# A change to a kernel

A Trainium2 kernel in Tile. Each change is traced through the code before it is run; then its result is given, and at the end why.

## The inputs

From the reference program:

~~~python
D_MODEL = 1024
BATCH = 1
SEQ = 512
DEPTH = 2
CTX_LEN = 256
GRID_W = 64
N_EVEN = (DEPTH + 1) // 2
N_ODD = DEPTH // 2
EPS = 1e-6
RET_HEADS = 4
RET_HEAD_DIM = D_MODEL // 8
RET_W = RET_HEADS * RET_HEAD_DIM
RET_CHUNK = 128
ROPE_BASE = 10000.0
ROPE_PAIRS = (RET_HEAD_DIM // 8, 3 * RET_HEAD_DIM // 16, 3 * RET_HEAD_DIM // 16)
CONV_CH = D_MODEL // 2
CONV_K = 31
EVEN_IN = 4 * RET_W + 2 * CONV_CH
EVEN_MIX = RET_W + CONV_CH
POOL_CH = D_MODEL // 2
POOL_WINDOWS = (2, 4, 8, 16)
POOL_GROUPS = len(POOL_WINDOWS)
POOL_GC = POOL_CH // POOL_GROUPS
SG_CH = D_MODEL // 2
SG_GROUPS = 4
SG_GC = SG_CH // SG_GROUPS
SG_CHUNK = 128
ODD_IN = POOL_CH + 2 * SG_CH
ODD_MIX = POOL_CH + SG_CH
D_FF = ((8 * D_MODEL // 3 + 255) // 256) * 256
kernel_name = 'hybrid_retention_conformer_pool_gmlp_prefix_dit'
_first_inputs = setup_inputs
_narrow_inputs = setup_inputs
~~~

The reference program's inputs, by name, type and shape:

~~~text
x: float32 [1, 512, 1024]
c: float32 [1, 1024]
ctx: float32 [1, 256, 1024]
c_ctx: float32 [1024]
ada_w: float32 [2, 1024, 6144]
ada_b: float32 [2, 6144]
norm_w: float32 [2, 2, 1024]
even_w_in: float32 [1, 1024, 3072]
even_w_out: float32 [1, 1024, 1024]
ret_decay_logit: float32 [1, 2, 4]
conv_dw_w: float32 [1, 31, 512]
conv_ln_w: float32 [1, 512]
conv_ln_b: float32 [1, 512]
odd_w_in: float32 [1, 1024, 1536]
odd_w_out: float32 [1, 1024, 1024]
pool_w: float32 [1, 4, 128, 128]
pool_scale: float32 [1, 512]
sg_ln_w: float32 [1, 512]
sg_ln_b: float32 [1, 512]
sg_w: float32 [1, 4, 128, 128]
sg_b: float32 [1, 4, 128]
ffn_w_gate: float32 [2, 1024, 2816]
ffn_w_up: float32 [2, 1024, 2816]
ffn_w_down: float32 [2, 2816, 1024]
final_norm_w: float32 [1024]
~~~

## The kernel

This version passes the check below. Parts that the changes do not touch are left out, as marked.

~~~python
from contextlib import ExitStack
import numpy as np
import concourse.bass as bass
import concourse.tile as tile
from concourse import mybir
from concourse._compat import with_exitstack
F32 = mybir.dt.float32
F32R = mybir.dt.float32r
BF16 = mybir.dt.bfloat16
AF = mybir.ActivationFunctionType
ALU = mybir.AluOpType
P = 128
D = 1024
KD = 8
T = 512
C = 256
NH = 4
CONV_K = 31
DFF = 2816
EPS = 1e-6
WINDOWS = (2, 4, 8, 16)
GRID_W = 64
# ... lines 23 to 29 stand in the diff
Q_AT = (5, 6, 6, 7)
Q_REST = (0.1, 0.1, 0.2, 0.2)
G_AT = (12.0, 17.0, 22.0, 27.0)
CTX_AT = (30.0, 34.0) + tuple(43.0 + 1.8 * i for i in range(8))
# ... lines 34 to 40 stand in the diff
AR_BUFS = 3
ADA_AHEAD = 6
PUT_DMA = range(4, 8)
WAYS = ((19, None), (20, "slots"), (21, "slots"), (22, "f"), (23, None))
R0_AT = 4.0
PREP_D = ((0, 1), (0, 4), (1, 4))
N0 = 5
PREP = 0.6
ADA_AT = 3
BANKS_G = 6
WAY_V = ("slots", "slots", None, None)
WAY_F = ("extra", None, "slots", None)
PREP_V = ((1, 6),)
PREP_F = ((1, 6),)
PREPARED = 3
AT_ONCE = 4
LATE = 2
SIDE = 5
SIDE_FIRST = 1
SIDE_EACH = 2
SIDE_STEP = 3.5
LATE_STEP = 2
COLD = 3.0
# ... lines 64 to 72 stand in the diff
V_CLW = 136
V_CLB = 140
V_PSC = 144
V_CW = 148
V_N = 272
K_ID = 0
K_EDGE = 128
K_LW = 154
K_N = 160
def edge_cols():
    cols = []
    for w in WINDOWS:
        left = w // 2
# ... lines 86 to 125 left out
class Plan:
    INTO = {"PE": 0.29, "DVE": 0.13, "ACT": 0.13, "POOL": 0.2, "DMA": 1.4}
    def __init__(self):
# ... lines 129 to 131 left out
        self.filler = []
        self.lead = 0.3
        self.table = None
        self.before = {}
    def begin(self):
# ... lines 137 to 141 left out
        self.read = {}
        self.begun = set()
# ... lines 144 to 155 left out
    def run(self, eng, us, ins, out):
# ... lines 157 to 168 left out
        self.begun.add(out.name)
        for i in ins:
            self.read[i.name] = end
    def at(self, when, step):
        self.agenda.append((when, step))
        self.agenda.sort(key=lambda e: e[0])
    def poll(self):
        self.inside = True
        while self.agenda and self.agenda[0][0] <= self.now:
            self.agenda.pop(0)[1]()
        while self.filler and self.free["DVE"] <= self.now + self.lead:
            self.filler.pop(0)[1]()
# ... lines 181 to 185 left out
    def until(self, done):
        n = 0
        while not done():
# ... lines 189 to 191 left out
    def spawn(self, steps):
        def step():
            wait = next(steps, None)
# ... lines 195 to 199 left out
    def main(self, start, out):
        if self.on and not self.inside:
            b = self.before.get(out.name) if out is not None else None
            if b in self.begun:
# ... lines 204 to 210 left out
def trunk_kernel(ctx: ExitStack, tc: tile.TileContext, A, out: bass.AP):
    nc = tc.nc
    const = ctx.enter_context(tc.tile_pool(name="const", bufs=1))
    xres = ctx.enter_context(tc.tile_pool(name="xres", bufs=1))
    wraw = ctx.enter_context(tc.tile_pool(name="wraw", bufs=4))
    whl = ctx.enter_context(tc.tile_pool(name="whl", bufs=5))
    act = ctx.enter_context(tc.tile_pool(name="act", bufs=ACT_SLOTS))
# ... lines 218 to 227 left out
    def bank(kind="g"):
        b = banks[kind].pop(0)
        banks[kind].append(b)
        t = psum.tile([P, 512], F32, name=nm("p" + kind), tag=f"p{b}")
        plan.before[t.name], held[b] = held[b], t.name
        return t
    def by_use(bs):
        return sorted(bs, key=lambda b: plan.read.get(held[b], 1e9 if held[b] in plan.begun else 0.0))
# ... lines 236 to 244 left out
        def f(**kw):
            latest[0] = op(**kw).ins
            us = fixed + kw["in0"].free_size() / 945
            dve[0] += us
            plan.run("DVE", us, [v for n, v in kw.items() if hasattr(v, "free_size") and n != "out"], kw["out"])
        return f
    def pooled(op):
        def f(**kw):
            op(**kw)
            us = 0.35 if "in0" in kw and "in1" not in kw else 0.3 + 0.165 * kw["out"].free_size()
            plan.run("POOL", us, [v for n, v in kw.items() if hasattr(v, "free_size") and n != "out"], kw["out"])
# ... lines 256 to 271 left out
        nc.tensor.matmul(ps, L, R, start=start, stop=stop)
# ... lines 273 to 280 left out
    STT = noted(nc.vector.scalar_tensor_tensor, 0.12)
    GTS = pooled(nc.gpsimd.tensor_scalar)
    GTT = pooled(nc.gpsimd.tensor_tensor)
    vec = const.tile([P, V_N], F32, name="vec")
    kst = const.tile([P, K_N], F32, name="kst")
    lgz = const.tile([P, 8], F32, name="lgz")
    nc.scalar.dma_start(out=lgz, in_=A["ret_decay_logit"].partition_broadcast(P))
    ident = kst[:, K_ID:K_ID + P]
    ones = const.tile([P, P], F32, name="ones")
    nc.vector.memset(ones, 1.0)
    mhalf = const.tile([P, 4], F32, name="mhalf")
    nc.vector.memset(mhalf, -0.5)
    eps = const.tile([P, 1], F32, name="eps")
# ... lines 294 to 300 stand in the diff
        nc.sync.dma_start(out=x, in_=A["xT"][k * P:(k + 1) * P, :])
        xT.append(x)
    nc.sync.dma_start(out=kst, in_=A["kst"])
    cbx = const.tile([P, D], F32, name="cbx")
    filler = []
    pace = {"rate": 0.0, "due": 0.0, "place": False, "lead": LEAD}
    def place(piece):
        at = latest[0]
        if pace["place"]:
            with tc.issue_after(at):
                piece()
        else:
            piece()
        latest[0] = at
    agenda = []
    def tick(us):
# ... lines 317 to 319 left out
        while agenda and agenda[0][0] <= pe[0]:
            agenda.pop(0)[1]()
        if pace["rate"] is None:
            dve[0] = max(dve[0], pe[0] - 0.3)
            while filler and dve[0] + filler[0][0] <= pe[0] + pace["lead"]:
                place(filler.pop(0)[1])
        elif filler:
            pace["due"] += us * pace["rate"]
            while filler and pace["due"] >= filler[0][0]:
                cost, piece = filler.pop(0)
                pace["due"] -= cost
                place(piece)
        else:
            pace["due"] = 0.0
    def at(when, *steps):
        agenda.extend(zip(when, steps))
        agenda.sort(key=lambda e: e[0])
    def flush():
        while agenda:
            agenda.pop(0)[1]()
    def drain(keep=0):
        while len(filler) > keep:
            place(filler.pop(0)[1])
    def low_part(lo, src, hi, name):
        def steps():
# ... lines 345 to 355 left out
        if plan.on:
            plan.spawn(steps())
        else:
            list(steps())
    def split_w(raw, cols, name, pool=None):
        hi = (pool or whl).tile([P, 1024], F32R, name=nm("wh"), tag="wh")
        lo = (pool or whl).tile([P, 1024], F32R, name=nm("wl"), tag="wl")
        ACT(out=hi[:, :cols], in_=raw, func=AF.Copy)
        low_part(lo[:, :cols], raw, hi[:, :cols], name)
        return hi, lo
    def load_w(w, k0, kn, c0, cn, name=None):
        per = 1024 // cn
        res = []
        with tc.high_priority(offset=AHEAD):
            for a in range(0, kn, per):
                n = min(kn - a, per)
                raw = wraw.tile([P, 1024], F32, name=nm("raw"), tag="raw")
                r0 = (k0 + a) * P
                nc.sync.dma_start(out=raw[:, :n * cn].rearrange("p (k c) -> p k c", c=cn),
                                  in_=w[r0:r0 + n * P, c0:c0 + cn].rearrange("(k p) c -> p k c", p=P))
                with ExitStack() as behind:
                    for ins in gate:
                        behind.enter_context(tc.issue_after(ins))
                    hi, lo = split_w(raw[:, :n * cn], n * cn, name)
                for k in range(n):
                    s = slice(k * cn, (k + 1) * cn)
# ... lines 382 to 384 left out
    def feeder(order):
        raw = []
        W = {o[3]: [] for o in order}
        todo = list(order)
        def fetch():
            if len(raw) < len(order):
                w, r0, c0 = order[len(raw)][:3]
                r = wraw.tile([P, 1024], F32, name=nm("raw"), tag="raw")
                with tc.high_priority(offset=AHEAD):
                    nc.sync.dma_start(out=r.rearrange("p (k c) -> p k c", c=512),
                                      in_=w[r0:r0 + 2 * P, c0:c0 + 512].rearrange("(k p) c -> p k c", p=P))
                raw.append(r)
        def prepare():
            n = len(order) - len(todo)
            name, way = todo.pop(0)[3:]
            if way == "slots":
                W[name] += [split(raw[n][:, :T], name='f'), split(raw[n][:, T:], name='f')]
            else:
# ... lines 403 to 405 left out
                hi, lo = split_w(raw[n], 1024, way, pool)
# ... lines 407 to 409 left out
    def mm1(ps, L, R, first, last):
        MM(ps, L, R, start=first, stop=last)
# ... lines 412 to 418 left out
    def mm3(ps, L, R, first, last):
        (lh, ll), (rh, rl) = L, R
        MM(ps, lh, rl, start=first, stop=False)
        MM(ps, lh, rh, start=False, stop=False)
        MM(ps, ll, rh, start=False, stop=last)
# ... lines 424 to 426 left out
    def paired(tiles, operands, after=lambda k: None):
        for a in range(0, len(tiles), 2):
            ps = [bank() for _ in range(2)]
# ... lines 430 to 435 left out
    def gemm(w, kn, c0, ntile, rhs, evac, k0=0, name=None):
        cn = ntile * P
        per = 1024 // cn
        ps = [bank() for _ in range(ntile)]
        for ka in range(0, kn, per):
            kb = min(kn, ka + per)
            W = load_w(w, k0 + ka, kb - ka, c0, cn, name)
            for i in range(ntile):
                for k in range(ka, kb):
                    hi, lo = W[k - ka]
                    s = slice(i * P, (i + 1) * P)
                    mm3(ps[i], (hi[:, s], lo[:, s]), rhs[k], k == 0, k == kn - 1)
        for i in range(ntile):
            evac(i, ps[i])
    def gemm_acc(w, k0, kn, rhs, gate, name=None):
        for half in range(2):
            def ev(i, ps):
                d = half * 4 + i
                STT(out=xT[d], in0=ps, scalar=gate[:, d:d + 1], in1=xT[d], op0=ALU.mult, op1=ALU.add)
            gemm(w, kn, half * 512, 4, rhs, ev, k0, name)
    def rstd_diag(ss, mean_scale):
        n = ss.shape[1]
        nt = n // P
        p4 = bank("m")
        for j in range(nt):
            MM(p4[:, j:j + 1], ss[:, j * P:(j + 1) * P], ones[:, 0:1], start=True, stop=True)
        v = sm(4, "v")[:, :nt]
        TS(out=v, in0=p4[:, :nt], scalar1=mean_scale, scalar2=EPS, op0=ALU.mult, op1=ALU.add)
        r = sm(4, "r")
        GTT(out=r[:, :nt], in0=v, in1=mhalf[:, :nt], op=ALU.pow)
        dg = slot()
        for j in range(nt):
# ... lines 468 to 473 left out
    def sumsq(tiles):
        n = tiles[0].shape[1]
        sums = []
        for t in tiles:
            q = slot()[:, :n]
            ACT(out=q, in_=t, func=AF.Square)
            if len(sums) == 2:
                TT(out=q, in0=sums.pop(0), in1=q, op=ALU.add)
# ... lines 482 to 484 left out
    def norm_half(c, sums, scales, h, ready):
# ... lines 486 to 489 left out
        nt = n // P
        for j in range(nt):
            MM(p4[:, j:j + 1], total[:, j * P:(j + 1) * P], ones[:, 0:1], start=True, stop=True)
        yield [p4[:, :nt]]
        v = sm(4, "v")[:, :nt]
        TS(out=v, in0=p4[:, :nt], scalar1=1.0 / D, scalar2=EPS, op0=ALU.mult, op1=ALU.add)
        r = sm(4, "r")
        GTT(out=r[:, :nt], in0=v, in1=mhalf[:, :nt], op=ALU.pow)
        yield [r[:, :nt]]
        a, s = scales()
        dg = slot()[:, :n]
        for j in range(nt):
# ... lines 502 to 506 left out
        def sub():
            k, kw = late.pop(0)
            STT(**kw)
            ready.append(k)
        for k in range(KD):
# ... lines 512 to 514 left out
            STT(out=t, in0=xT[k][:, c], scalar=a[:, k:k + 1], in1=pb, op0=ALU.mult, op1=ALU.mult)
# ... lines 516 to 526 left out
    def residuals(last, finish, prep=(), at_once=AT_ONCE, end=False):
# ... lines 528 to 530 left out
        def residual(d, i, ps, put, sums):
            yield [ps]
            put()
# ... lines 534 to 544 left out
            if switch[0]:
                ACT(out=first, in_=q[:, :4], func=switch.pop())
# ... lines 547 to 553 left out
            if sums:
                TT(out=q, in0=sums.pop(), in1=q, op=ALU.add)
# ... lines 556 to 559 left out
        for i, c in enumerate(HALVES):
            sums = []
            d = 0
            while d < KD:
                m = at_once if i == d == 0 else 1
                for j, (ps, put) in enumerate(last(range(d, d + m), c)):
                    plan.spawn(residual(d + j, i, ps, put, sums))
                    for _ in range(prep.count((i, d + j))):
# ... lines 568 to 571 left out
    def bridge(last, scales, head, prepare, prep, at_once=AT_ONCE):
        h = [(slot(F32R), slot(F32R)) for _ in range(KD)]
        ready = [[], []]
        prepare_next[0] = prepare
        residuals(last, lambda i, sums: norm_half(HALVES[i], sums, scales, h, ready[i]), prep, at_once)
        for i, c in enumerate(HALVES):
# ... lines 578 to 580 left out
    def put_of(d, ps, c, gate):
        return lambda: STT(out=xT[d][:, c], in0=ps, scalar=gate[:, d:d + 1], in1=xT[d][:, c],
                           op0=ALU.mult, op1=ALU.add)
    def last_of(W, rhs, gate):
        def last(ds, c):
            ps = [bank()[:, :256] for _ in ds]
# ... lines 587 to 590 left out
        return last
    def cross(W, rhs, gate, order, scales, head, prep, func, end=lambda: None):
        drain()
        V, fetch, prepare = feeder(order)
        for _ in order:
            fetch()
        for _ in range(PREPARED):
# ... lines 598 to 607 left out
    def gate_half(W, sg):
        def head(c, h):
            ps = [bank() for _ in range(4)]
            late = LATE if c.start else 0
            for k in range(KD):
                yield k
                for i in range(4):
                    for j in range(k + 1) if i == 3 and k == late else (k,) if i < 3 or k > late else ():
                        mm3(ps[i][:, :256], cols_of(W[j], i), (h[j][0][:, c], h[j][1][:, c]), j == 0, j == KD - 1)
            for i in range(4):
                ACT(out=sg[i][:, c], in_=ps[i][:, :256], func=AF.Silu)
        return head
    def scale_vec(scale, l, i):
        a = const.tile([P, KD], F32, name=nm("av"))
        o = V_NORM + (2 * l + i) * 8
        STT(out=a, in0=scale, scalar=1.0, in1=vec[:, o:o + 8], op0=ALU.add, op1=ALU.mult)
# ... lines 624 to 631 stand in the diff
        mods[(l, m)] = md
        def piece(d):
            def f():
                raw = araw[0].tile([P, D], F32, name=nm("ar"), tag="ar", bufs=AR_BUFS)
                r0 = m * D + d * P
                nc.sync.dma_start(out=raw, in_=A["ada_wT"][l, r0:r0 + P, :])
                row_dot(raw, cbx, acc[:, d:d + 1])
                if d == KD - 1:
                    o = V_ADAB + 48 * l + 8 * m
                    TT(out=md, in0=acc, in1=vec[:, o:o + 8], op=ALU.add)
            return f
        return [(1.2, piece(d)) for d in range(KD)]
    def ada_row(pool, which):
        raw = pool.tile([P, D], F32, name=nm("ar"), tag="ar")
        todo = [(l, m, d) for l, m in which for d in range(KD)]
        accs = {}
        for l, m in which:
            accs[(l, m)] = const.tile([P, KD], F32, name=nm("acc"))
            mods[(l, m)] = const.tile([P, KD], F32, name=nm("mod"))
        def load(n):
            if n < len(todo):
                l, m, d = todo[n]
                nc.sync.dma_start(out=raw, in_=A["ada_wT"][l, m * D + d * P:m * D + (d + 1) * P, :])
        def piece(n, l, m, d):
            def f():
                row_dot(raw, cbx, accs[(l, m)][:, d:d + 1])
                load(n + 1)
                if d == KD - 1:
                    o = V_ADAB + 48 * l + 8 * m
                    TT(out=mods[(l, m)], in0=accs[(l, m)], in1=vec[:, o:o + 8], op=ALU.add)
            return f
        return lambda: load(0), [(1.2, piece(n, *t)) for n, t in enumerate(todo)]
    def ada_ahead(which, n_ar):
        accs = {m: const.tile([P, KD, 2], F32, name=nm("acc")) for m in which}
        raws = {}
        todo = [(m, d) for m in which for d in range(KD)]
        for m in which:
            mods[(0, m)] = const.tile([P, KD], F32, name=nm("mod"))
        def load():
            if len(raws) == len(todo):
                return
            m, d = todo[len(raws)]
            w = A["ada_wT"][0, m * D + d * P:m * D + (d + 1) * P, :]
            if len(raws) < n_ar:
                raw = araw[0].tile([P, D], F32, name=nm("ar"), tag="ar", bufs=AR_BUFS)
                nc.sync.dma_start(out=raw, in_=w)
                raws[(m, d)] = raw[:, :T], raw[:, T:]
            else:
                raws[(m, d)] = slot(), slot()
                for i, raw in enumerate(raws[(m, d)]):
                    nc.sync.dma_start(out=raw, in_=w[:, i * T:(i + 1) * T])
        def piece(m, d, i):
            def f():
                row_dot(raws[(m, d)][i], cbx[:, i * T:(i + 1) * T], accs[m][:, d, i:i + 1])
                if i:
                    load()
                if i and d == KD - 1:
                    acc = accs[m]
                    TT(out=mods[(0, m)], in0=acc[:, :, 0], in1=acc[:, :, 1], op=ALU.add)
                    o = V_ADAB + 8 * m
                    TT(out=mods[(0, m)], in0=mods[(0, m)], in1=vec[:, o:o + 8], op=ALU.add)
            return f
# ... lines 694 to 699 stand in the diff
                if k < HOLD:
                    raw = pool.tile([P, D], F32, name=nm("ar"), tag="ar", bufs=START_BUFS)
                else:
                    raw = whl.tile([P, D], F32, name=nm("ar"), tag=("wh", "wl")[m])
                r0 = m * D + k * P
                nc.sync.dma_start(out=raw, in_=A["ada_wT"][0, r0:r0 + P, :])
                raws.append(raw)
            return raws
        crow = []
        for i in range(2):
            cr = pool.tile([P, D], F32, name=nm("ar"), tag="ar", bufs=START_BUFS)
            nc.gpsimd.dma_start(out=cr[0:1, :], in_=A["c2"][i:i + 1, :])
            crow.append(cr)
        raws = []
        wrs = []
        def load_wr(k):
            wr = wraw.tile([P, D], F32, name=nm("raw"), tag="raw")
            nc.sync.dma_start(out=wr, in_=w_in[k * P:(k + 1) * P, 2048:3072])
            wrs.append(wr)
        cacc = const.tile([P, 2, KD], F32, name="cacc")
        acol = const.tile([P, KD], F32, name="acol")
        xacc = const.tile([P, 2, KD], F32, name="xacc")
        adab = vec[:, V_ADAB:V_ADAB + 16].rearrange("p (m d) -> p m d", m=2)
        cbc = pool.tile([P, D], F32, name="cbc")
        hx = []
        def warm(n, rhs):
            ps = bank()
            for _ in range(n):
# ... lines 728 to 734 left out
        def dots(k, m):
            row_dot(raws[k][m], cbx, xacc[:, m, k:k + 1], last=False)
        def cols(k):
            TT(out=xacc[:, :, k:k + 1], in0=xacc[:, :, k:k + 1], in1=adab[:, :, k:k + 1], op=ALU.add)
            STT(out=acol[:, k:k + 1], in0=xacc[:, 1, k:k + 1], scalar=1.0, in1=vec[:, V_NORM + k:V_NORM + k + 1],
# ... lines 740 to 752 left out
        def q_load():
            wr = wraw.tile([P, 1024], F32, name=nm("raw"), tag="raw")
            r0 = 2 * len(q_raw) * P
            nc.sync.dma_start(out=wr.rearrange("p (k c) -> p k c", c=512),
                              in_=w_in[r0:r0 + 2 * P, 0:512].rearrange("(k p) c -> p k c", p=P))
# ... lines 758 to 764 left out
        lg = const.tile([P, 8], F32, name="lg")
# ... lines 766 to 771 left out
        for k in range(KD):
# ... lines 773 to 775 left out
            if len(sums) == 2:
                TT(out=q, in0=sums.pop(0), in1=q, op=ALU.add)
            sums.append(q)
            if k == 0:
# ... lines 780 to 796 left out
                nlg = const.tile([P, 8], F32, name="nlg")
# ... lines 798 to 808 left out
        TS(out=v, in0=p4[:, :4], scalar1=1.0 / D, scalar2=EPS, op0=ALU.mult, op1=ALU.add)
# ... lines 810 to 826 left out
        ps = [bank() for _ in range(8)]
        ps = ps[4:] + ps[:4]
        for k in range(KD):
# ... lines 830 to 833 left out
            else:
                W = [(wh[0], lo_of(wrs[k][:, :T], wh[0]))]
            t = slot()
            if k == 0:
                STT(out=t, in0=xT[k], scalar=acol[:, k:k + 1], in1=pb, op0=ALU.mult, op1=ALU.mult)
# ... lines 839 to 844 left out
            if k:
                W = [(wh[0], lo_of(wrs[k][:, :T], wh[0]))]
# ... lines 847 to 854 left out
            if k == 0:
                tl = slot(F32R)
                STT(out=tl, in0=t, scalar=xacc[:, 0, k:k + 1], in1=th.bitcast(F32), op0=ALU.add, op1=ALU.subtract)
                hx.append((th, tl))
            else:
                hx.append((th, lo_of(t, th)))
            if k == 0:
                dots(1, 0)
            for i in (4, 5, 6, 7, 0, 1, 2, 3):
                hi, lo = W[i // 4]
                s = slice((i % 4) * P, (i % 4 + 1) * P)
                mm3(ps[i], (hi[:, s], lo[:, s]), hx[k], k == 0, k == KD - 1)
# ... lines 867 to 871 left out
            for _ in range(Q_AT.count(k)):
# ... lines 873 to 877 left out
        for _ in range(N0):
            ctx_cols.pop(0)[1]()
# ... lines 880 to 888 left out
        return hx, us, ctx_cols, cacc, lg, nlg, Wq
    def even_mix(dpool, hx, us, ctx_cols, cacc, lg, nlg, Wq):
# ... lines 891 to 896 left out
        order = [(w_in, 2 * b * P, c0, name, name) for c0, name in ((1536, "g"), (512, "k"), (1024, "v")) for b in range(4)]
        order += [(w_out, 2 * (b + o) * P, c0, name, name)
                  for o, name in ((0, "r"), (2, "c")) for c0 in (0, 512) for b in range(2)]
# ... lines 900 to 903 left out
        for _ in range(2):
# ... lines 905 to 916 left out
        def tap(i, n):
            def f():
                j = order_j[n]
                wcol = cwc[:, i * CONV_K + j:i * CONV_K + j + 1]
                o, src = span(j)
                if n == 0:
                    cv[i] = slot()
                    ACT(out=cv[i], in_=us[i], func=AF.Copy, scale=wcol)
                else:
                    STT(out=cv[i][:, o], in0=us[i][:, src], scalar=wcol, in1=cv[i][:, o], op0=ALU.mult, op1=ALU.add)
            return f
        rope_x = [slot() for _ in range(2)]
# ... lines 929 to 947 left out
        filler.extend(ctx_cols)
        taps = [(0.65, tap(i, j)) for j in range(CONV_K) for i in range(1, 4)]
        late = [(0.65, tap(0, j)) for j in range(CONV_K - SIDE)]
        for n, piece in enumerate(late):
            taps.insert(LATE_STEP * n, piece)
        for n, piece in enumerate(ada(0, 2)):
            taps.insert(20 + n * (ADA_AT + 1), piece)
        filler.extend(taps)
# ... lines 956 to 965 left out
        def ctx_diag():
            cdg.append(rstd_diag(css[0], 1.0 / D))
# ... lines 968 to 971 left out
        ac = const.tile([P, KD], F32, name="ac")
        def ctx_mod(k):
            if k == 0:
                STT(out=ac, in0=cacc[:, 1, :], scalar=1.0, in1=vec[:, V_NORM:V_NORM + 8], op0=ALU.add, op1=ALU.mult)
# ... lines 976 to 984 left out
        for i, ps in paired(range(NH), lambda i, k: (cols_of(Wq[k], i), hx[k])):
# ... lines 986 to 991 left out
        ps = [bank() for _ in range(4)]
        prepare()
        for ka in range(0, KD, 2):
            for i in range(4):
                for k in (ka, ka + 1):
                    mm3(ps[i], cols_of(W["g"][k], i), hx[k], k == 0, k == KD - 1)
            after(ka + 1)
        for i in range(4):
            ev_g(i, ps[i])
        lw = const.tile([P, 2, 2, 4], F32, name="lw")
        xb = const.tile([P, 4], F32, name="xb")
# ... lines 1003 to 1012 left out
        for i, ps in paired(range(NH), lambda i, k: (cols_of(W["k"][k], i), hx[k])):
            kx.append(rope(ps, T, rope_x[0], rope_x[1]))
        kc = []
        for j, ps in paired(range(2), lambda j, k: (cols_of(hc[k], j), W["k"][k]), lambda k: k < KD - 1 and after(k)):
# ... lines 1017 to 1028 left out
        for j, ps in paired(range(2), lambda j, k: (cols_of(hc[k], j), W["v"][k])):
            vd = [slot() for _ in range(2)]
# ... lines 1031 to 1048 left out
        def decay(h):
# ... lines 1050 to 1052 left out
            STT(out=t2[:, mid], in0=lin[:, mid], scalar=lg[:, h:h + 1], in1=t2[:, mid], op0=ALU.mult, op1=ALU.min)
# ... lines 1054 to 1072 left out
        done = [0]
        def freed(k):
            done[0] += 1
            if done[0] > KD:
                after(k)
        for j, ps in paired(range(4), lambda j, k: (cols_of(hx[k], j), W["v"][k]), freed):
# ... lines 1079 to 1102 left out
        def conv_norm():
# ... lines 1104 to 1112 left out
            for i in range(4):
                t = slot()
                STT(out=t, in0=pmn, scalar=-1.0 / 512, in1=cv[i], op0=ALU.mult, op1=ALU.add)
# ... lines 1116 to 1126 left out
            pairs = [(slot(F32R), slot(F32R)) for _ in range(4)]
            late = []
            def sub():
                n, i, kw = late.pop(0)
                TT(**kw)
                conv_cat[(n, i)] = pairs[i][0][:, HALVES[n]], kw["out"]
            for n, c in enumerate(HALVES):
# ... lines 1134 to 1181 left out
        def side_taps(n):
            for _ in range(min(n, len(side))):
                j = side.pop(0)
# ... lines 1185 to 1192 left out
        plan.filler = filler
        plan.begin()
        filler.append((0.0, lambda: plan.spawn(conv_norm())))
        load, dots = ada_ahead((3, 4), 3)
        for _ in range(ADA_AHEAD):
            load()
        filler.extend(dots)
# ... lines 1200 to 1221 left out
        def put_dma(d, ps):
            yield [ps]
            if d not in PUT_DMA:
                STT(out=xT[d], in0=ps, scalar=mods[(0, 2)][:, d:d + 1], in1=xT[d], op0=ALU.mult, op1=ALU.add)
# ... lines 1226 to 1233 left out
        ps = [bank() for _ in range(4)]
# ... lines 1235 to 1249 left out
        def last(ds, c):
            n = HALVES.index(c)
            ps = [bank()[:, :256] for _ in ds]
# ... lines 1253 to 1264 left out
        sg4 = [slot() for _ in range(4)]
        h = bridge(last, scales, gate_half(W["f"], sg4), prepare, PREP_D, 1)
        plan.on = False
        return h, sg4
    def v_half(V, c, h):
        tiles = range(c.start // P, c.stop // P)
        ps = [bank() for _ in tiles]
# ... lines 1272 to 1280 left out
        for ps in v_banks:
# ... lines 1282 to 1284 left out
    def odd_layer(dpool, hx):
# ... lines 1286 to 1309 left out
        def ev_p(i, ps):
# ... lines 1311 to 1326 left out
            STT(out=m, in0=cur[:, o:o + T], scalar=1.0 / w, in1=t[:, PAD:PAD + T], op0=ALU.mult, op1=ALU.subtract)
# ... lines 1328 to 1334 left out
        gemm(w_in, KD, 0, 4, hx, ev_p, name='op')
# ... lines 1336 to 1340 left out
        gemm(w_in, KD, 512, 4, hx, ev_u, name='ou')
# ... lines 1342 to 1354 left out
                                 sgw[:, g * P:(g + 1) * P], start=True, stop=True)
            t = slot()
            TT(out=t.rearrange("p (n q) -> p n q", n=4), in0=ps.rearrange("p (n q) -> p n q", n=4),
               in1=bcr[2][:, g * P:(g + 1) * P].unsqueeze(1).broadcast_to([P, 4, P]), op=ALU.add)
            TT(out=t, in0=t, in1=u[g], op=ALU.mult)
            sg_cat.append(split(t))
        gemm_acc(A["odd_w_out"], 0, 4, pool_cat, mods[(1, 2)], 'oa')
        drain()
        a = scale_vec(mods[(1, 4)], 1, 1)
        sg = [slot() for _ in range(4)]
        order = [(A["ffn_w_gate"][1], 2 * b * P, 0, "f", WAY_F[b]) for b in range(4)]
        W = [load_w(A["odd_w_out"], 4, 4, c0, 512, 'ol') for c0 in (0, 512)]
        h = cross(W, sg_cat, mods[(1, 2)], order, lambda: (a, mods[(1, 3)]),
# ... lines 1368 to 1374 stand in the diff
            self.preps, self.made, self.summed = [], [], 0
            self.by_dma = set()
            self.q = {}
        def load(self, key, w, r0, rows, c0, cn):
            self.loads.append((key, w, r0, rows, c0, cn))
            self.last.append(None)
            return len(self.loads) - 1
        def fetch(self):
            while len(self.raws) < len(self.loads):
                n = len(self.raws)
                if n >= self.RAWS and self.last[n - self.RAWS] >= len(self.made):
                    return
                key, w, r0, rows, c0, cn = self.loads[n]
                own = n % self.RAWS >= 4
                raw = (self.pool if own else wraw).tile([P, 1024], F32, name=nm("raw"), tag="rawx" if own else "raw",
                                                        **({"bufs": self.RAWS - 4} if own else {}))
                nc.sync.dma_start(out=raw[:, :rows * cn].rearrange("p (k c) -> p k c", c=cn),
                                  in_=w[r0 * P:(r0 + rows) * P, c0:c0 + cn].rearrange("(k p) c -> p k c", p=P))
                self.raws.append(raw)
                self.q[key] = [raw[:, :rows * cn]]
        def prep(self, key, uses, sums=None):
            n = len(self.preps)
            for u in uses:
                self.last[u] = n
            self.preps.append((key, sums))
# ... lines 1400 to 1406 left out
        def ahead(self, n):
            while len(self.made) < min(n, len(self.preps)):
# ... lines 1409 to 1413 left out
                parts = [(x, slice(i * w, (i + 1) * w)) for i, x in enumerate(src)]
# ... lines 1415 to 1424 left out
    def combine(a, b, op, out=None):
        out = out or [slot() for _ in range(2)]
# ... lines 1427 to 1433 left out
    def blocks(h, pool):
        n1, n2 = HALVES
        n = n1.stop
        B = {"11": [tuple(x[:, n1] for x in h[k]) for k in range(4)],
# ... lines 1438 to 1441 left out
            def f():
                t = F[name] = pool.tile([P, 4 * n], F32, name=nm("gp"), tag="gp")
                for k in range(4):
                    hi, lo = h[4 * j + k]
                    TT(out=t[:, k * n:(k + 1) * n], in0=hi[:, c].bitcast(F32), in1=lo[:, c].bitcast(F32), op=ALU.add)
            return f
        def sub(out, a, b):
            def f():
                o, x, y = ([F[t]] for t in (out, a, b))
                combine(x, y, ALU.subtract, o)
            return f
        def both(name, f):
            def g():
                B[name] = []
                for c in (slice(0, T), slice(T, 2 * T)):
                    hi, lo = split(F[f][:, c])
                    B[name] += [(hi[:, :n], lo[:, :n]), (hi[:, n:], lo[:, n:])]
            return g
        return B, [quarter("11", 0, n1), quarter("12", 0, n2), sub("11", "12", "11"), quarter("22", 1, n2),
                   sub("12", "22", "12"), sub("22", "22", "11"), both("t2", "22"), both("t1", "11"),
                   quarter("21", 1, n1), sub("21", "21", "22"), both("t3", "12"), both("t4", "21")]
    class Gate:
        def __init__(self, pool, nt, later):
            self.np, self.later = nt // 2, later
            self.t = [pool.tile([P, 1024], F32, name=nm("gp"), tag="gp") for _ in range(2)]
# ... lines 1467 to 1470 left out
        def put(self, i, j, ps, sb=None):
            o = self.at(i, j)
            if sb is None:
                ACT(out=o, in_=self.view(ps), func=AF.Silu)
            else:
                TT(out=o, in0=self.view(ps), in1=self.view(sb), op=ALU.add)
                self.later.append(lambda: ACT(out=o, in_=o, func=AF.Silu))
    class Up:
        def __init__(self, gate):
            self.g = gate
        def put(self, i, j, ps, sb=None):
            o = self.g.at(i, j)
            if sb is not None:
                t = slot()[:, :sb.free_size()]
                TT(out=t, in0=ps, in1=sb, op=ALU.add)
                ps = t
            TT(out=o, in0=self.g.view(ps), in1=o, op=ALU.mult)
    def ffn(l, begun, end, pool, spare, by_dma):
        gate_of_h = list(gate)
        wg, wu, wd = A["ffn_w_gate"][l], A["ffn_w_up"][l], A["ffn_w_down"][l]
        h, sg0 = begun
        g5 = mods[(l, 5)]
        line = Line(pool)
        steps = []
        later, filler = [], []
        start_spare, spare = spare
        n = HALVES[0].stop
        def straight(w, r0, kn, c0, rhs, done, nt=4):
# ... lines 1499 to 1523 stand in the diff
            q = line.q
            load = {}
            for x, r0, cc in (("11", 0, c0), ("21", 0, c0 + hw), ("22", 4, c0 + hw), ("12", 4, c0)):
                load[x] = line.load(key(x), w, r0, 4, cc, hw)
            def s2():
                q[key("s1")] = combine(q[key("21")], q[key("22")], ALU.add)
                q[key("s2")] = combine(q[key("s1")], q[key("11")], ALU.subtract)
            def s3():
                q[key("s3")] = combine(q[key("11")], q[key("21")], ALU.subtract, q[key("21")])
            def s4():
                q[key("s4")] = combine(q[key("12")], q[key("s2")], ALU.subtract, q[key("12")])
            acc, tmp = {}, {}
            def product(to, a, b, fresh, after, uses=(), sums=None):
                m = line.prep(key(a), [load[x] for x in uses], sums)
                def f():
                    hi, lo = line.made[m]
                    if fresh:
                        acc[to] = bank()
                    for p in range(nt // 2):
                        for k in range(4):
                            s = slice(k * hw + p * P, k * hw + (p + 1) * P)
                            o = acc[to][:, p * n:(p + 1) * n]
                            rh, rl = B[b][k]
                            for j, (x, y) in enumerate(((hi, rl), (hi, rh), (lo, rh))):
                                nc.tensor.matmul(o, x[:, s], y, start=fresh and p == k == j == 0, stop=False,
                                                 skip_group_check=True)
                steps.append((f, lambda: after(acc[to][:, cols])))
            def first(ps):
                tmp["out"] = make()
                tmp["u"] = slot()[:, cols]
                ACT(out=tmp["u"], in_=ps, func=AF.Copy)
            def second(ps):
                TT(out=tmp["u"], in0=ps, in1=tmp["u"], op=ALU.add)
            def third(ps):
# ... lines 1558 to 1569 stand in the diff
                    if gate().np == 1:
                        hi, lo = slot(F32R), slot(F32R)
                    else:
                        hi, lo = (pool.tile([P, 1024], F32R, name=nm("gp"), tag="gp") for _ in range(2))
                    for m in range(gate().np):
                        s = slice(m * T, (m + 1) * T)
                        ACT(out=hi[:, s], in_=gate().t[t][:, s], func=AF.Copy)
                        TT(out=lo[:, s], in0=gate().t[t][:, s], in1=hi[:, s].bitcast(F32), op=ALU.subtract)
                        G.append((hi[:, s], lo[:, s]))
                return f
            return [half(0), half(1)]
        B, made_of_h = blocks(h, pool)
        def up(c0, sg, nt):
            G = []
            def ev_up(i, ps):
                t = sg[i]
                TT(out=t, in0=ps, in1=t, op=ALU.mult)
                G.append((slot(F32R), slot(F32R)))
                ACT(out=G[i][0], in_=t, func=AF.Copy)
                for j in range(max(0, i - 1), i + 1 if i == nt - 1 else i):
                    TT(out=G[j][1], in0=sg[j], in1=G[j][0].bitcast(F32), op=ALU.subtract)
            straight(wu, 0, KD, c0, lambda: h, ev_up, nt)
            return G
        def ev_gate(i, ps):
            sg1.append(slot())
            ACT(out=sg1[i], in_=ps, func=AF.Silu)
        sg1 = []
        line.by_dma.update(range(by_dma))
# ... lines 1598 to 1619 stand in the diff
        for c0 in (0, T):
            for k in range(0, 4, 2):
                key = ("last", c0, k)
                W.append(line.prep(key, [line.load(key, wd, done[0] + k, 2, c0, T)]))
        with tc.manual_schedule(engines=by_hand):
            with tc.high_priority(offset=AHEAD), ExitStack() as behind:
                for ins in gate_of_h:
                    behind.enter_context(tc.issue_after(ins))
                line.fetch()
                line.ahead(DEPTH)
            start_spare()
            m = 0
            for f, after in steps:
                if f is None:
                    after()
                    continue
                if spare and (m < KD or m % SPARE == 0):
                    spare.pop(0)[1]()
                f()
                m += 1
                line.sums(m + DEPTH)
                todo, later[:] = later[:], []
                if after:
                    after()
# ... lines 1644 to 1652 stand in the diff
        Wt = [line.made[i] for i in W]
        cut = [[(hi[:, s], lo[:, s]) for hi, lo in Wt[2 * c:2 * c + 2] for s in (slice(0, T), slice(T, 2 * T))] for c in range(2)]
        return end(cut, done[2], g5)
    by_hand |= {mybir.EngineType.DVE, mybir.EngineType.Activation, mybir.EngineType.PE}
    with ExitStack() as even:
        with tc.manual_schedule(engines=by_hand):
            with tc.tile_pool(name="start", bufs=1) as pool:
                begun = even_start(pool)
            banks.update(g=[0, 1, 2, 3], m=[4, 5, 6, 7])
            begun = even_mix(even.enter_context(tc.tile_pool(name="even", bufs=1)), *begun)
    banks.update(g=list(range(BANKS_G)), m=list(range(BANKS_G, 8)))
    def to_odd(W, rhs, gate):
        a = scale_vec(mods[(1, 1)], 1, 0)
        order = [(A["odd_w_in"], 2 * b * P, 1024, "v", WAY_V[b]) for b in range(4)]
        return cross(W, rhs, gate, order, lambda: (a, mods[(1, 0)]), v_half, PREP_V, AF.Gelu, v_end)
# ... lines 1668 to 1675 stand in the diff
        begun = odd_layer(pool, hx)
    def tail(W, rhs, gate):
        n = HALVES[0].stop
        def finish(i, sums):
            c = HALVES[i]
            p4 = [bank("m"), bank()]
            for m, q in enumerate(sums):
                yield [q]
                for j in range(2):
                    MM(p4[j][:, :1], q[:, j * P:(j + 1) * P], ones[:, 0:1], start=m == 0, stop=m == len(sums) - 1)
            yield [p[:, :1] for p in p4]
            v = sm(4, "v")[:, :2]
            for j in range(2):
                TS(out=v[:, j:j + 1], in0=p4[j][:, :1], scalar1=1.0 / D, scalar2=EPS, op0=ALU.mult, op1=ALU.add)
# ... lines 1690 to 1698 left out
            for k in range(0, KD, 2):
                o = slot()
                for d in range(2):
                    STT(out=o[:, n * d:n * (d + 1)], in0=xT[k + d][:, c],
# ... lines 1703 to 1715 left out
    with tc.tile_pool(name="gp", bufs=GP_BUFS) as pool:
        ffn(1, begun, tail, pool, ada_row(ar, [(1, 5)]), 0)
def kernel(**inputs):
# ... lines 1719 to 1750 left out
    A = {n: nc.dram_tensor(f"in_{n}", a.shape, F32, kind="ExternalInput").ap() for n, a in arrays.items()}
    out = nc.dram_tensor("outT", (D, T), F32, kind="ExternalOutput").ap()
# ... lines 1753 to 1756 left out
~~~

## The check

Each version is built for the chip and then run in the instruction-level simulator with its race detector on. The run must end, and the outputs must be finite and agree with the reference within bounds. A version can fail by a data race, a semaphore race, a deadlock, NaN or inf, wrong values, a read of memory that it has not written, or a refusal by the build. The simulator fills memory that was never written with NaN and refuses most reads of bytes that still belong to an earlier tile. Tile gives a tile its slot at its first write; tiles of one tag take their slots in the order in which the code first writes them, while other ready work may be reordered; a deadlock over slots is found when the kernel is built.

## Change 1, to the kernel above

~~~diff
--- before.py
+++ after.py
@@ -23,7 +23,7 @@
 HALVES = (slice(0, 256), slice(256, 512))
 PAIRS = (16, 24, 24)
 AHEAD = 100
-ADA_RATE = 0.12
+ADA_RATE = 0.2
 START_BUFS = 6
 DL = ('q', 'k', 'v', 'r', 'c', 'f')
 LEAD = 2.0
@@ -34,7 +34,7 @@
 CSS_AT = 26.0
 LW_AT = 42.0
 DX_AT = (80.0, 84.0, 88.0, 92.0)
-ACT_SLOTS = 46
+ACT_SLOTS = 45
 WARM0 = 1
 WARM2 = 2
 HOLD = 3
@@ -64,9 +64,8 @@
 SEVENS = (4, 4, 4, 4)
 GP_BUFS = 6
 DEPTH = 5
-SPARE = 2
+SPARE = 3
 BY_DMA = 8
-FILLS = (0, 1, 1, 0, 1, 1, 1, 1, 2, 2, 2)
 V_ADAB = 0
 V_NORM = 96
 V_FIN = 128
@@ -294,7 +293,6 @@
     nc.vector.memset(eps, EPS)
     first = const.tile([P, 4], F32, name="first")
     ACT(out=first, in_=mhalf, func=AF.Exp)
-    dump = const.tile([P, D], BF16, name="dump")
     xT = []
     for k in range(KD):
         x = xres.tile([P, T], F32, name=f"x{k}")
@@ -624,8 +622,9 @@
         return a
     mods = {}
     araw = [None]
+    dump = [None]
     def row_dot(raw, row, dst, last=True):
-        STT(out=raw if last else dump, in0=raw, scalar=1.0, in1=row, op0=ALU.mult, op1=ALU.mult, accum_out=dst)
+        STT(out=raw if last else dump[0], in0=raw, scalar=1.0, in1=row, op0=ALU.mult, op1=ALU.mult, accum_out=dst)
     def ada(l, m):
         acc = const.tile([P, KD], F32, name=nm("acc"))
         md = const.tile([P, KD], F32, name=nm("mod"))
@@ -694,6 +693,7 @@
         return load, [(0.65, piece(m, d, i)) for m, d in todo for i in range(2)]
     def even_start(pool):
         w_in = A["even_w_in"]
+        dump[0] = pool.tile([P, D], BF16, name="dump")
         def load_ada(k):
             raws = []
             for m in range(2):
@@ -1368,7 +1368,7 @@
                   lambda V, c, h: gate_half(V["f"], sg)(c, h), PREP_F, AF.Silu)
         return h, sg
     class Line:
-        RAWS = 5
+        RAWS = 6
         def __init__(self, pool):
             self.pool = pool
             self.loads, self.last, self.raws = [], [], []
@@ -1499,25 +1499,27 @@
             ps = []
             per, cn = 8 // nt, nt * P
             for ka in range(0, kn, per):
+                kb = min(kn, ka + per)
                 key = (w.name, w.offset, r0 + ka, c0)
-                i = line.load(key, w, r0 + ka, per, c0, cn)
+                i = line.load(key, w, r0 + ka, kb - ka, c0, cn)
                 m = line.prep(key, [i])
-                def f(ka=ka, m=m):
+                def f(ka=ka, kb=kb, m=m):
                     if not ps:
                         ps.extend(bank() for _ in range(nt))
                     hi, lo = line.made[m]
                     for i in range(nt):
-                        for k in range(ka, ka + per):
+                        for k in range(ka, kb):
                             s = slice((k - ka) * cn + i * P, (k - ka) * cn + (i + 1) * P)
                             mm3(ps[i], (hi[:, s], lo[:, s]), rhs()[k], k == 0, k == kn - 1)
-                steps.append((f, (lambda: [done(i, p) for i, p in enumerate(ps)]) if ka + per == kn else None))
+                steps.append((f, (lambda: [done(i, p) for i, p in enumerate(ps)]) if kb == kn else None))
         def down(f0, nt, G):
-            for half in range(2):
-                def put(i, ps, half=half):
-                    d = half * 4 + i
+            def piece(d0):
+                def put(i, ps):
+                    d = d0 + i
                     STT(out=xT[d], in0=ps, scalar=g5[:, d:d + 1], in1=xT[d], op0=ALU.mult, op1=ALU.add)
-                straight(wd, f0, nt, half * T, lambda: G, put)
-        def seven(w, c0, nt, B, make):
+                return lambda: straight(wd, f0, nt, d0 * P, lambda: G, put, 2)
+            return [piece(d0) for d0 in range(0, KD, 2)]
+        def seven(w, c0, nt, B, make, between=lambda: None):
             hw = nt // 2 * P
             cols = slice(0, nt // 2 * n)
             key = lambda x: (w.name, w.offset, c0, x)
@@ -1558,12 +1560,19 @@
                 tmp["x"] = slot()[:, cols]
                 TT(out=tmp["x"], in0=ps, in1=tmp["u"], op=ALU.add)
             product("a", "11", "11", True, first, ["11"])
+            between()
             product("b", "s2", "t2", True, second, ["11", "22"], s2)
+            between()
             product("c", "s1", "t1", True, third)
+            between()
             product("d", "s3", "t3", True, lambda ps: tmp["out"].put(1, 1, ps, tmp["x"]), ["21", "11"], s3)
+            between()
             product("a", "12", "21", False, lambda ps: tmp["out"].put(0, 0, ps), ["12"])
+            between()
             product("c", "s4", "22", False, lambda ps: tmp["out"].put(0, 1, ps, tmp["u"]), ["12"], s4)
+            between()
             product("d", "22", "t4", False, lambda ps: tmp["out"].put(1, 0, ps, tmp["u"]), ["22"])
+            between()
         def rows_of(gate, G):
             def half(t):
                 def f():
@@ -1598,22 +1607,24 @@
         filler.extend(made_of_h)
         G = up(0, sg0, 4)
         straight(wg, 0, KD, 4 * P, lambda: h, ev_gate, 2)
-        down(0, 4, G)
         f0, done = 6, (4, 2, up(4 * P, sg1, 2))
+        for f in down(0, 4, G):
+            f()
         for nt in SEVENS:
             gt = []
+            todo = down(*done)
+            count = [0]
+            def between(todo=todo, count=count):
+                count[0] += 1
+                if count[0] % 3 == 0 and todo:
+                    todo.pop(0)()
             def new(gt=gt, nt=nt):
                 gt.append(Gate(pool, nt, later))
                 return gt[0]
-            seven(wg, f0 * P, nt, B, new)
-            if done and f0 + nt < DFF // P:
-                down(*done)
-                done = None
-            seven(wu, f0 * P, nt, B, lambda gt=gt: Up(gt[0]))
+            seven(wg, f0 * P, nt, B, new, between)
+            seven(wu, f0 * P, nt, B, lambda gt=gt: Up(gt[0]), between)
             G = []
             steps.append((None, lambda gt=gt, G=G: filler.extend(rows_of(lambda: gt[0], G))))
-            if done:
-                down(*done)
             done = f0, nt, G
             f0 += nt
         W = []
@@ -1644,9 +1655,8 @@
                 line.ahead(m + DEPTH)
                 for g in todo:
                     g()
-                for _ in range(FILLS[m] if m < len(FILLS) else 1):
-                    if filler:
-                        filler.pop(0)()
+                if filler:
+                    filler.pop(0)()
             for g in later + filler + [f for _, f in spare]:
                 g()
         banks.update(g=list(range(BANKS_G)), m=list(range(BANKS_G, 8)))
@@ -1668,8 +1678,8 @@
     ar = ctx.enter_context(tc.tile_pool(name="ada", bufs=1))
     banks.update(g=list(range(8)), m=list(range(BANKS_G, 8)))
     with tc.tile_pool(name="gp", bufs=GP_BUFS) as pool:
-        hx = ffn(0, begun, to_odd, pool, ada_row(ar, [(0, 5)] + [(1, m) for m in range(4)]), BY_DMA)
-    start, filler[:] = ada_row(ar, [(1, 4)])
+        hx = ffn(0, begun, to_odd, pool, ada_row(ar, [(0, 5)] + [(1, m) for m in range(3)]), BY_DMA)
+    start, filler[:] = ada_row(ar, [(1, 3), (1, 4)])
     pace.update(rate=ADA_RATE, due=0.0, place=True)
     start()
     with tc.tile_pool(name="odd", bufs=1) as pool, tc.tile_pool(name="one", bufs=1) as extra[0]:
~~~

### Trace

1. Hunks in order.
 - `ADA_RATE` goes 0.12 to 0.2.
 - `ACT_SLOTS` goes 46 to 45 (2 KiB slots).
 - `SPARE` goes 2 to 3, and `FILLS` is removed.
 - `dump` (bf16, 2 KiB) moves from `const` to the "start" pool through `dump[0]`.
 - `RAWS` goes 5 to 6, so tag `rawx` has 2 buffers.
 - `straight` gets `kb`. `down` becomes four closures of two output tiles each.
 - `seven` gets `between()` after each of its 7 products.
 - In `ffn`, the second `up` moves before `down(0, 4, G)`, and later downs are popped by `between`.
 - One filler runs per step.
 - `(1, 3)` moves from the ffn 0 spares to the odd filler.

2. Space. `rawx` grows by 4 KiB (1024 fp32). `const` gives back 1024 × 2 = 2 KiB and `act` gives back 2 KiB, so the ffn phases are level: +4096 - 2048 - 2048 = 0. The start phase gains 2 KiB in its pool and loses 4 KiB elsewhere. Every other phase shrinks.

3. Is `dump[0]` used outside its pool's life? It is set on entry to `even_start`, before `dots`, whose `row_dot(..., last=False)` is the only printed writer of it. The calls in `ada`, `ada_row` and `ada_ahead` take `last=True` and write `raw`. The `ctx_cols` pieces run partly in `even_mix`, after "start" has closed, and their bodies are left out. The name says that the last use of a row overwrites it, but this cannot be settled from print.

4. Modulation vectors. Ffn 0 spares hold `(0,5),(1,0),(1,1),(1,2)`: 32 pieces. `g5 = mods[(0,5)]` gets its value from piece 7, popped at m=7. The first residual STT now comes after step m=8, so it follows. `to_odd` reads (1,1) and (1,0). Leftover spares are emitted by `later + filler + [f for _, f in spare]` before `end(...)`. The odd layer's `gemm_acc` reads (1,2), which is made there too. (1,3) and (1,4) form 16 filler pieces, and `drain()` stands before `scale_vec(mods[(1, 4)], ...)` and the `cross` that reads (1,3). The single `raw` of `ada_row` is rewritten by `load(n + 1)` only after its dot, an order Tile tracks.

5. Step order: `up` m=0..3, gate m=4,5, second `up` m=6,7, `down` m=8..11 (kn=4, nt=2, per=4: one step each). The first seven's `a` is m=12. `sg1` is filled after m=5, before its use at m=7. `G` of the first `up` is filled after m=3.

6. Do the 12 `made_of_h` fillers finish in time at one per step? Entry j runs at the end of step j: t2 at 6, t1 at 7, t3 at 10, t4 at 11. Product `b` reads t2 at m=13 and `c` reads t1 at m=14. `d` and its second use come later still. All keys exist.

7. `between` counts 1 to 14 over both sevens and pops at 3, 6, 9, 12: after c, c2, b', a2'. That is exactly four pieces, so no down is lost. Defaults bind each trip's own `todo` and `count`. `piece(d0)` covers d = 0..7, two by two. The last `done` is not built as a down and goes to `end(cut, done[2], g5)` with the "last" weights, as before. From the second trip on, `G` comes from `rows_of`: its halves run after a and b, and the first down runs after c. They are therefore filled.

8. Shapes. For (4, 2): kn=2, nt=2, kb=2, so the load is 2 rows × 256 columns = 512 columns, and `kb == kn` closes the group. The old `ka + per == kn` would have missed it. `self.q[key] = [raw[:, :rows * cn]]` is 512 wide, the first prepared single source of that width. Preps 0 to 7, the `by_dma` ones, are all 1024 wide. How `ahead` takes `w` is in left-out lines; the printed load is generic, so nothing shows a mismatch.

9. Raw ring. n%6 in 0..3 uses `wraw` (4 buffers), 4 and 5 use `rawx` (2), and load n is emitted only after the prep that last uses load n-6, which is what `self.last[n - self.RAWS]` tests. One trip loads g0..g3, D1, D2, u0..u3, D3, D4. u0 waits on g0, last used by d (prep 16), and is needed at prep 21. u2 waits on g2, last used by d2 (prep 20), and is needed for s2 at prep 22, run by `sums(23)` with 22 already made. The next g2 waits on u2 (prep 29) and is needed at 31. No cycle results.

10. PSUM. Bank calls per trip run a, b, c, D1×2, d, D2×2, a', b', D3×2, c', d', D4×2: 16 calls. With 8 banks, a (0) returns at 8, c (2) at 10, d (5) at 13, each after its last accumulation and evacuation. With 6 banks, a (0) returns at 6 (D2, after a2), c at 8, d at 11, a' (8) at 14 (D4, after a2'). An open group never has its bank given away, so another group's start flag, which the Trainium skill's PSUM page says clears bits over the whole bank, cannot hit it.

11. Act slots. Around m=10: h 16, first G 8, second G 4, t2 and t1 8, s2 2, t3 4 = 42. Adding t4 gives 46 against 45. Can this deadlock? t4 is written after step 11's matmuls in code, and those are the last readers of the first G (8). They need nothing from t4, so DVE, which writes its fourth tile, only waits. During seven 1: h 16, t 16, G 4, u, x and t 3, s1 and s2 4 = 43 at most. This fits. Peaks in the even part and `cross` cannot be totalled from print.

12. `gp` slots (6). The four F tiles die with t1..t4. After that, two gate tiles plus four row tiles make 6. Next gate tiles are first written at d and a2, after both halves have read the old ones. New row tiles are written after the following a, when D4 has finished with the old four. It closes on the first-write order.

13. Weighing: no printed line yields a fault. The riskiest new access is a down reading `G` inside a seven, closed by `rows_of` halves running two steps earlier. What remains open is a slot deadlock with 45 slots, the 512-wide prep, and `dump[0]` in unseen `ctx_cols` lines. The forecast is a pass.

Verdict before the run: it passes the check (chance of passing: 83 in 100).

### Result

The version passed the check.

## Why change 1 passed

A near version read memory that it had not written, or went out of bounds:

~~~text
RuntimeError: Attempt to read data for sbuf tensor mod556_2910 (id: 479) accessed memory that's uninitialized
~~~

From that version to this one:

~~~diff
--- before.py
+++ after.py
@@ -1608,7 +1608,7 @@
         G = up(0, sg0, 4)
         straight(wg, 0, KD, 4 * P, lambda: h, ev_gate, 2)
+        f0, done = 6, (4, 2, up(4 * P, sg1, 2))
         for f in down(0, 4, G):
             f()
-        f0, done = 6, (4, 2, up(4 * P, sg1, 2))
         for nt in SEVENS:
             gt = []
~~~

The tight spot is `g5 = mods[(l, 5)]`. Its vector is written only by the eighth spare piece, under `if d == KD - 1`. The step loop pops one piece per step while `m < KD`, before `f()`, so that write is emitted at m=7. The first residual `STT` with `scalar=g5[:, d:d + 1]` must come no earlier.

Here the first `up` takes m=0 to 3, the gate takes 4 and 5, and the second `up` takes 6 and 7. `for f in down(0, 4, G)` therefore starts at m=8, one step after the write. In the near version the downs took m=6 to 9. With `kn` 4 and `nt` 2, each new piece is one step with its own `after()`, so `STT` for d=0 and 1 read `g5` at m=6.

The message names the tile `mod556_2910`, not yet written when it was read; `nm("mod")` gives such a name. That it is `mods[(0, 5)]` is likely; the message gives no key. The kernel before the change also placed its down at m=6, but there a half took two steps, so its first `STT` came at m=7, after that step's pop.

The deciding rule comes from the code and the message: a reader emitted before its writer reads unwritten bytes, since Tile orders accesses to the same bytes as the code emits them.

On a chip. No chip run of this version is shown, and a pass in the simulator leaves that open.

The trace in hindsight. The forecast was right. Step 4 decided it: piece 7 is popped at m=7 and the first residual `STT` follows m=8, with step 5's recount of the steps behind it. Step 4 did this for `ffn` 0 only; `ffn` 1 has the same order and eight pieces of its own. Step 13 put the greatest risk in `G` inside a seven, not in this margin of one step. Steps 3, 8 and 11 rested partly on left-out lines. The pass settles their open doubts in the simulator: `dump[0]`, the 512-wide prep and the 45 slots.

To carry over. When residual steps are split finer or moved earlier in a stepped schedule, count the step at which the first `STT` reads its gate vector, and the step at which the spare pieces finish writing it, including whether the pop precedes `f()`.
